# A change to a kernel

A Trainium2 kernel in raw Bass. Each change is traced through the code before it is run; then its result is given, and at the end why.

## The inputs

From the reference program:

~~~python
D_MODEL = 1024
BATCH = 1
SEQ = 256
DEPTH = 1
M_HEADS = 4
M_DQK = 128
M_DV = 128
M_CHUNK = 64
CONV_W = 4
F_HEADS = 8
F_DH = 64
Q_BLOCK = 128
N_EXPERTS = 32
TOP_K = 4
D_FF = D_MODEL
SWIGLU_ALPHA = 1.702
SWIGLU_LIMIT = 7.0
MOE_BLOCK = 256
DN_ALPHA = (2.0 * DEPTH) ** 0.25
DN_BETA = (8.0 * DEPTH) ** -0.25
LN_EPS = 1e-5
M_W = M_HEADS * M_DV
F_W = F_HEADS * F_DH
MQK_W = 2 * M_HEADS * M_DQK
MQK_OFF = 0
MV_OFF = MQK_OFF + MQK_W
MO_OFF = MV_OFF + M_W
MI_OFF = MO_OFF + M_W
MF_OFF = MI_OFF + M_HEADS
FQ_OFF = MF_OFF + M_HEADS
FK_OFF = FQ_OFF + F_W
FV_OFF = FK_OFF + F_W
FF_OFF = FV_OFF + F_W
GM_OFF = FF_OFF + F_HEADS
GF_OFF = GM_OFF + D_MODEL
IN_COLS = GF_OFF + D_MODEL
SPLIT_IDX = (MV_OFF, MO_OFF, MI_OFF, MF_OFF, FQ_OFF, FK_OFF, FV_OFF, FF_OFF, GM_OFF, GF_OFF)
kernel_name = "hybrid_mlstm_fox_moe_deepnorm"
_drawn_inputs = setup_inputs
def setup_inputs(seed: int = 0) -> dict:
    key = jax.random.key(seed)
    ks = jax.random.split(key, 20)
    L, D, E, F = DEPTH, D_MODEL, N_EXPERTS, D_FF
    def nrm(k, shape, scale):
        return jax.random.normal(k, shape, jnp.float32) * scale
    col_scale = np.ones((IN_COLS,), np.float32)
    col_scale[MV_OFF:MV_OFF + M_W] = DN_BETA
    col_scale[FV_OFF:FV_OFF + F_W] = DN_BETA
    b_off = np.zeros((IN_COLS,), np.float32)
    b_off[MF_OFF:MF_OFF + M_HEADS] = np.linspace(3.0, 6.0, M_HEADS)
    b_off[FF_OFF:FF_OFF + F_HEADS] = np.linspace(1.0, 5.0, F_HEADS)
    x = nrm(ks[0], (BATCH, SEQ, D), 1.0)
    w_in = nrm(ks[1], (L, D, IN_COLS), D ** -0.5) * jnp.asarray(col_scale)
    b_in = nrm(ks[2], (L, IN_COLS), 0.02) + jnp.asarray(b_off)
    m_conv_w = nrm(ks[3], (L, CONV_W, MQK_W), CONV_W ** -0.5)
    m_conv_b = nrm(ks[4], (L, MQK_W), 0.02)
    m_norm_g = 1.0 + nrm(ks[5], (L, M_W), 0.02)
    w_bm = nrm(ks[6], (L, M_W, D), DN_BETA * M_W ** -0.5)
    w_bf = nrm(ks[7], (L, F_W, D), DN_BETA * F_W ** -0.5)
    w_o = nrm(ks[8], (L, D, D), DN_BETA * D ** -0.5)
    ln1_g = 1.0 + nrm(ks[9], (L, D), 0.02)
    ln1_b = nrm(ks[10], (L, D), 0.02)
    w_router = nrm(ks[11], (L, D, E), D ** -0.5)
    b_router = nrm(ks[12], (L, E), 0.01)
    w_gu = nrm(ks[13], (L, E, D, 2 * F), DN_BETA * D ** -0.5)
    b_gu = nrm(ks[14], (L, E, 2 * F), 0.02)
    w_dn = nrm(ks[15], (L, E, F, D), DN_BETA * F ** -0.5)
    b_dn = nrm(ks[16], (L, E, D), 0.02)
    ln2_g = 1.0 + nrm(ks[17], (L, D), 0.02)
    ln2_b = nrm(ks[18], (L, D), 0.02)
    return {"x": x, "w_in": w_in, "b_in": b_in, "m_conv_w": m_conv_w, "m_conv_b": m_conv_b,
            "m_norm_g": m_norm_g, "w_bm": w_bm, "w_bf": w_bf, "w_o": w_o,
            "ln1_g": ln1_g, "ln1_b": ln1_b, "w_router": w_router, "b_router": b_router,
            "w_gu": w_gu, "b_gu": b_gu, "w_dn": w_dn, "b_dn": b_dn,
            "ln2_g": ln2_g, "ln2_b": ln2_b}
def setup_inputs(seed=0):
    import zlib
    import numpy as np
    out = dict(_drawn_inputs(seed))
    spreads = {}
    factors = {'m_conv_b': 8.0,
     'm_norm_g': 31.057,
     'b_router': 6.943,
     'b_gu': 8.0,
     'b_dn': 6.31,
     'ln2_g': 23.808,
     'ln2_b': 24.01,
     'w_bf': 3.361}
    for name, (base, spread) in spreads.items():
        noise = np.random.default_rng([zlib.crc32(name.encode()), seed]).standard_normal(out[name].shape)
        drawn = base * np.exp(spread * noise) if base else spread * noise
        out[name] = __import__('jax').numpy.asarray(drawn.astype(out[name].dtype))
    for name, factor in factors.items():
        out[name] = (out[name] * factor).astype(out[name].dtype)
    return out
~~~

## The kernel

This version passes the check below. Parts that the changes do not touch are left out, as marked.

~~~python
from contextlib import ExitStack
import concourse.bass as bass
from concourse import mybir
F32 = mybir.dt.float32
BF16 = mybir.dt.bfloat16
F32R = mybir.dt.float32r
I32 = mybir.dt.int32
U32 = mybir.dt.uint32
ALU = mybir.AluOpType
ACT = mybir.ActivationFunctionType
AX = mybir.AxisListType
P = 128
D = 1024
T = 256
TT = T // P
KC = D // P
M_HEADS, M_D = 4, 128
F_HEADS, F_D = 8, 64
CONV_W = 4
E = 32
TOP_K = 4
D_FF = 1024
SLOTS = 64
MAX_ITEMS = T * TOP_K // SLOTS + E - 1
ITEMS = MAX_ITEMS + 1
GATHER_FIRST = 7
ALPHA = 2.0 ** 0.25
LN_EPS = 1e-5
SW_ALPHA, SW_LIMIT = 1.702, 7.0
NEG = -1e30
MQK, MV, MO, MI, MF, FQ, FK, FV, FF, GM, GF = 0, 1024, 1536, 2048, 2052, 2056, 2568, 3080, 3592, 3600, 4624
GROUPS = [MQK, MQK + 512, MV, FQ, FK, FV, MO, GM, GM + 512, GF, GF + 512]
TOKEN_MAJOR = {2, 5}
W_B0, W_B1, W_O0, W_O1, WO_MID = 11, 12, 13, 14, 15
RAW_REGIONS = 3
REGIONS = 6
RWORDS = KC * 512
ARENA = 9372
SLOT_WORDS = 2 * D_FF
SLOTS_E = 12
HALF = SLOTS_E // 2
THIRD = HALF * SLOT_WORDS
GU_SLOTS = KC
SPLITS = 4
TAIL = ["Y0", "Y1", "Y2", "O0", "Y3", "O1", "Y4", "O2", "Y5", "O3", "Y6", "Y7", "O4", "O5", "O6", "O7"]
TAIL_AT = 4 * len(GROUPS)
N_SPLIT = TAIL_AT + len(TAIL)
BLOCK_UNIT, BLOCK_BANK = [], []
# ... lines 49 to 55 left out
def tail_unit(name):
    return TAIL_AT + TAIL.index(name)
def last_unit(n):
    return 4 * n + 3 if n < 11 else tail_unit({W_B0: "Y3", W_B1: "Y7", W_O0: "O3", W_O1: "O7"}[n])
UNITS = [(1, [2 * u, 2 * u + 1]) for u in range(4)] + [(0, [0, 1, 2, 3]), (0, [4, 5, 6, 7])]
STEPS = [
# ... lines 62 to 64 left out
V_STEPS = [
# ... lines 66 to 68 left out
PARAM_ROWS = dict(mqk=0, mo=8, fq=12, fk=16, gm=20, gf=28, cw=36, cb=68, ng=76)
N_PARAM = 80
def build(nc, x, w_in, b_in, m_conv_w, m_conv_b, m_norm_g, w_bm, w_bf, w_o, ln1_g, ln1_b,
          w_router, b_router, w_gu, b_gu, w_dn, b_dn, ln2_g, ln2_b, out):
    with ExitStack() as ctx:
        def sb(name, shape, dt=F32):
            return ctx.enter_context(nc.sbuf_tensor(name, shape, dt))
        def sem(name):
            return ctx.enter_context(nc.semaphore(name))
        bank = [ctx.enter_context(nc.psum_tensor(f"bank{b}", [P, 512], F32)) for b in range(8)]
        with ExitStack() as early:
            early.enter_context(nc.sbuf_tensor("below_split", [P, 2 * THIRD], F32))
            split = early.enter_context(nc.sbuf_tensor("split", [P, THIRD], F32R))
        with ExitStack() as early:
            early.enter_context(nc.sbuf_tensor("below_heads", [P, THIRD - 4096], F32))
            heads_split = early.enter_context(nc.sbuf_tensor("heads_split", [P, 4096], F32R))
        ring = sb("ring", [P, 3 * THIRD])
        first = ring[:, 0:THIRD]
        arena = sb("arena", [P, ARENA])
        place, at = [first], [0]
        def parts(words, n, t):
            w = n * t
            return [words[:, k * w:(k + 1) * w].rearrange("p (b t) -> p b t", t=t) for k in range(2)]
        x_hi, x_lo = parts(split[:, 0:2 * KC * T], KC, T)
        y_hi, y_lo = x_hi, x_lo
        w_split = [split[:, 2 * KC * T + 2 * KC * P * k:2 * KC * T + 2 * KC * P * (k + 1)] for k in range(SPLITS)]
        wo_mid = sb("wo_mid", [P, 2 * D])
        hm_hi, hm_lo = parts(heads_split[:, 0:2048], 4, T)
        hf_hi, hf_lo = parts(heads_split[:, 2048:4096], 4, T)
        def region(n):
            o = THIRD + (n % RAW_REGIONS) * RWORDS
            return ring[:, o:o + RWORDS]
        def raw_pieces(k):
# ... lines 102 to 113 left out
        def split_pieces(k, part):
            w = w_split[k % SPLITS][:, part * KC * P:(part + 1) * KC * P]
            if k < TAIL_AT and k // 4 in TOKEN_MAJOR:
                return [w.rearrange("p (c n) -> p c n", n=512)]
            if k < TAIL_AT or TAIL[k - TAIL_AT][0] == "Y":
                return [w.rearrange("p (c n) -> p c n", n=P)]
            return [w]
        def slot(half, k):
            o = half % 3 * THIRD + k % HALF * SLOT_WORDS
            return ring[:, o:o + SLOT_WORDS]
        h = sb("h", [P, TT, D])
# ... lines 125 to 137 left out
        def take(words):
            at[0] += words
            return place[0][:, at[0] - words:at[0]]
        pt_words = take(6 * 512)
        PT = pt_words.rearrange("p (u n) -> p u n", n=512)
# ... lines 143 to 159 left out
        hfT = fqT
        assert at[0] == 4 * SLOT_WORDS
        qk = take(2048).rearrange("p (b t) -> p b t", t=T)
        fkz = take(2048).rearrange("p (b t) -> p b t", t=T)
        assert at[0] == THIRD
        place[0], at[0] = arena, 0
        ln_g, ln_b = wo_mid[:, 0:D], wo_mid[:, D:2 * D]
        moe_at = at[0]
        gm = take(2048).rearrange("p (b t) -> p b t", t=T)
        gf = take(2048).rearrange("p (b t) -> p b t", t=T)
        mo = take(1024).rearrange("p (b t) -> p b t", t=T)
        hmT = mo
        hT = gf
        moe_end, route_at = at[0], at[0]
        vm = take(TT * M_HEADS * (M_D + 1)).rearrange("p (a h d) -> p a h d", a=TT, h=M_HEADS)
        fv = take(TT * 512).rearrange("p (a n) -> p a n", a=TT)
# ... lines 176 to 178 left out
        row_mid = take(T).bitcast(BF16)
        route_end = at[0]
        rowpack = take(T)
        upad = take(2 * (T + 4)).rearrange("p (b t) -> p b t", b=2)
# ... lines 183 to 185 left out
        rrec = small[:, 64:96]
        msum = small[:, 96:128]
        hstat = small[:, 128:128 + 16]
        hrstd = small[:, 144:152]
        rden = small[:, 152:160]
        bn6 = small[:, 160:160 + 24]
        lstat = small[:, 184:184 + 4]
        lrstd = small[:, 188:190]
        colT = take(TT * 64).rearrange("p (a r) -> p a r", a=TT)
        em = take(8).rearrange("p (a h) -> p a h", a=TT)
        assert at[0] <= ARENA, at[0]
        at[0] = moe_at
        xgT = take(512).rearrange("p (c s) -> p c s", s=SLOTS)
        glu, sig, lin, half_act, act = (take(512) for _ in range(5))
        actT = take(512).rearrange("p (c s) -> p c s", s=P)
        ydn = take(512)
        pick = take(TT * SLOTS).rearrange("p (a s) -> p a s", a=TT)
        gated = take(TT * P).rearrange("p (a s) -> p a s", a=TT)
        gatedT = take(TT * P).rearrange("p (a t) -> p a t", a=TT)
        selb_w = take(SLOTS // 2)
        assert at[0] <= moe_end
        selb = selb_w.bitcast(BF16)[0:96, :]
        at[0] = route_at
        lg = take(TT * E).rearrange("p (a e) -> p a e", a=TT)
        br = take(E)
        top8 = take(TT * 8).rearrange("p (a k) -> p a k", a=TT)
        idx8 = take(TT * 8).rearrange("p (a k) -> p a k", a=TT)
        idxf = take(TT * 8).rearrange("p (a k) -> p a k", a=TT)
        ntop = take(2)
        gsum = take(2)
        mask = take(TT * E).rearrange("p (a e) -> p a e", a=TT)
        gexp = take(TT * E).rearrange("p (a e) -> p a e", a=TT)
        gpg = take(TT * 64).rearrange("p (a r) -> p a r", a=TT)
        gpgT = take(T).rearrange("p (a t) -> p a t", a=TT)[0:64]
        iota_e = take(E)
        iota_slot = take(SLOTS)
        iota_item = take(ITEMS)
        item_off = take(ITEMS)
        cnt = take(1)
        nb = take(1)
        st_col = take(1)
        start_sb = take(E)
        ownT = take(ITEMS)
        own = take(ITEMS)
        local = take(TT * ITEMS).rearrange("p (a i) -> p a i", a=TT)
        igate = take(TT * ITEMS).rearrange("p (a i) -> p a i", a=TT)
        slot1 = take(TT * E).rearrange("p (a e) -> p a e", a=TT)
        assert at[0] <= route_end, (at[0], route_end)
        mask3 = sb("mask3", [P, TT, 3, E], BF16)
        nbb = sb("nbb", [96, 1], BF16)
        nbB = sb("nbB", [32, P], BF16)
        table = upad.rearrange("p b t -> p (b t)")[0:1, :].bitcast(I32)
        items_end = table[:, 0:E + 1]
        last_item = table[:, E + 1:2 * E + 1]
        x_in = sem("x_in"); wg_in = sem("wg_in"); par_in = sem("par_in"); gb_in = sem("gb_in")
        bias_in = sem("bias_in"); vb_in = sem("vb_in"); wr_in = sem("wr_in"); br_in = sem("br_in")
        ln1_in = sem("ln1_in"); ln2_in = sem("ln2_in")
        blk_in = [sem(f"blk_in{n}") for n in range(16)]
        half_in = [sem(f"half_in{b}") for b in range(2)]
        hi_sb = sem("hi_sb"); lo_sb = sem("lo_sb"); unit_used = sem("unit_used")
        slot_in = [sem(f"slot_in{k}") for k in range(SLOTS_E)]
        out_done = sem("out_done")
        consts = sem("consts"); pool_chain = sem("pool_chain"); wg_zero = sem("wg_zero")
# ... lines 249 to 256 left out
        x_hi_sb = sem("x_hi_sb"); x_lo_sb = sem("x_lo_sb"); xT_a = sem("xT_a"); hf_hi_sb = sem("hf_hi_sb")
        hf_lo_sb = sem("hf_lo_sb"); hm_hi_sb = sem("hm_hi_sb"); hm_lo_sb = sem("hm_lo_sb"); par_sb = sem("par_sb"); u_sb = sem("u_sb"); qk_sb = sem("qk_sb")
        proj_sb = sem("proj_sb"); logexp = sem("logexp"); z_sb = sem("z_sb"); rows_sb = sem("rows_sb")
        col_sb = sem("col_sb"); em_sb = sem("em_sb"); row3_sb = sem("row3_sb"); conv_sb = sem("conv_sb"); tap_sb = sem("tap_sb"); csig = sem("csig")
        max_sb = sem("max_sb"); exp_sb = sem("exp_sb"); prob_sb = sem("prob_sb"); PT_sb = sem("PT_sb")
        hf_sb = sem("hf_sb"); dec_sb = sem("dec_sb"); ptm_sb = sem("ptm_sb"); num_sb = sem("num_sb")
        hvar = sem("hvar"); heads_stat = sem("heads_stat"); hstd = sem("hstd"); hn_sb = sem("hn_sb"); gates_sig = sem("gates_sig"); hm_sb = sem("hm_sb")
        y_sb = sem("y_sb"); y_sum = sem("y_sum"); y_hi_sb = sem("y_hi_sb"); var1 = sem("var1"); std1 = sem("std1"); h1_sb = sem("h1_sb")
        hT_a = sem("hT_a"); lgmax = sem("lgmax"); gexp_sb = sem("gexp_sb")
        mask_sb = sem("mask_sb"); nb_sb = sem("nb_sb"); gpg_sb = sem("gpg_sb"); gpgT_sb = sem("gpgT_sb"); own_sb = sem("own_sb")
        tables = sem("tables")
        v_chain = sem("v_chain"); a_chain = sem("a_chain")
        pick_sb = sem("pick_sb"); gated_sb = sem("gated_sb"); selb_sb = sem("selb_sb")
        glu_sb = sem("glu_sb"); sig_sb = sem("sig_sb"); act_sb = sem("act_sb"); moe_v = sem("moe_v")
        xg_sb = sem("xg_sb"); actT_sb = sem("actT_sb"); gatedT_sb = sem("gatedT_sb"); ydn_sb = sem("ydn_sb")
        var2 = sem("var2"); std2 = sem("std2"); fin_sb = sem("fin_sb")
        def chunks(w):
            return w.rearrange("(c p) n -> p c n", p=P)
        def rows(v):
            return v.rearrange("(r p) -> r p", p=P)
        win = w_in[0]
        bin_ = b_in[0]
        block = ctx.enter_context(nc.Block())
        @block.sync
        def _(sp):
            for tt in range(TT):
                sp.dma_start(h[:, tt, :], x[0, tt * P:(tt + 1) * P, :]).then_inc(x_in, 16)
            def load_block(n):
                if n == WO_MID:
                    sp.dma_start(wo_mid[:, :].rearrange("p (c n) -> p c n", n=D), chunks(w_o[0][512:768, :])).then_inc(blk_in[n], 16)
                elif n == W_O1:
# ... lines 288 to 325 left out
            def load_when_split(n):
                sp.wait_ge(lo_sb, last_unit(n - RAW_REGIONS) + 1)
                load_block(n)
# ... lines 329 to 333 left out
            sp.dma_start(br, b_router[0:1, :].to_broadcast([P, E])).then_inc(br_in, 16)
            def load_slot(k, e, half):
                dst = slot(half, k)
                if k < GU_SLOTS:
                    src = w_gu[0, e, k * P:(k + 1) * P, :] if isinstance(e, int) else \
                        w_gu[0][bass.ds(e, 1), k * P:(k + 1) * P, :].rearrange("a p n -> p (a n)")
                    sp.dma_start(dst, src).then_inc(slot_in[k], 16)
                else:
                    f0 = (k - GU_SLOTS) * 2 * P
                    src = chunks(w_dn[0, e, f0:f0 + 2 * P, :]) if isinstance(e, int) else \
                        w_dn[0][bass.ds(e, 1), f0:f0 + 2 * P, :].rearrange("a (c p) n -> p (a c) n", p=P)
                    sp.dma_start(dst.rearrange("p (c n) -> p c n", n=D), src).then_inc(slot_in[k], 16)
# ... lines 346 to 371 left out
            sp.wait_ge(tables, 1)
            def load_half(e, loaded, first, half, e_last):
                last = sp.value_load(last_item[0:1, bass.ds(e_last, 1)], min_val=0, max_val=MAX_ITEMS - 1)
                for k in range(first, first + HALF):
                    sp.wait_ge(slot_in[k], loaded)
                for k in range(first, first + HALF):
                    sp.wait_ge(released, last * SLOTS_E + ((k + HALF) % SLOTS_E + 1))
                    load_slot(k, e, half)
# ... lines 380 to 394 left out
            def link(ins):
                count[0] += 1
                ins.then_inc(pool_chain, 1)
                pool.wait_ge(pool_chain, count[0])
# ... lines 399 to 455 left out
        def _(pe):
            def transposes(src, banks, done, idn=ident):
                for g in range(4):
                    for c in range(2):
                        for tt in range(TT):
                            last = pe.transpose(bank[banks[g]][:, (c * TT + tt) * P:(c * TT + tt + 1) * P],
                                                src[:, tt, (2 * g + c) * P:(2 * g + c + 1) * P], idn[:, :])
                    last.then_inc(done, 1)
            def keep_busy(n, b):
                for _ in range(n):
                    pe.matmul(bank[b][:, 0:P], identb[:, :], ones_b[:, :], start=True, stop=True)
# ... lines 467 to 469 left out
            def product(out, stationary, moving, start, stop):
                (s_hi, s_lo), (m_hi, m_lo) = stationary, moving
                pe.matmul(out, s_hi, m_hi, start=start, stop=False)
                pe.matmul(out, s_hi, m_lo, start=False, stop=False)
                return pe.matmul(out, s_lo, m_hi, start=False, stop=stop)
# ... lines 475 to 536 left out
            def turn(u):
                pe.wait_ge(prob_sb, u + 1)
                if u >= 2:
                    pe.wait_ge(PT_sb, u - 1)
                for j in range(4):
                    last = pe.transpose(bank[4 + u % 2][:, j * P:(j + 1) * P], pr[:, u % 2, j * P:(j + 1) * P], ident[:, :])
                last.then_inc(T_ps, 1)
# ... lines 544 to 557 left out
            def decay(hd):
# ... lines 559 to 568 left out
                pe.matmul(bank[3][:, 0:T], qk[:, 4 + hd, 0:P], qk[:, hd, :], start=True, stop=True)
                pe.matmul(bank[3][:, T:T + P], qk[:, 4 + hd, P:T], qk[:, hd, P:T], start=True, stop=True).then_inc(B_ps, 1)
            def numerators(hd):
                pe.wait_ge(ptm_sb, hd + 1)
                if hd < 2:
                    pe.wait_ge(PT_sb, 5 + hd)
                if hd >= 2:
                    pe.wait_ge(num_sb, hd - 1)
                o = bank[4 + hd % 2]
                w = ptm[:, hd % 2, :]
                pe.matmul(o[:, 0:M_D + 1], w[:, 0:P], vm[:, 0, hd, :], start=True, stop=True)
                pe.matmul(o[:, T:T + M_D + 1], w[:, P:T], vm[:, 0, hd, :], start=True, stop=False)
                pe.matmul(o[:, T:T + M_D + 1], w[:, T:T + P], vm[:, 1, hd, :], start=False, stop=True).then_inc(N_ps, 1)
            kinds = {"S": scores, "T": turn, "V": values, "B": decay, "N": numerators}
            for k, steps in enumerate(STEPS):
# ... lines 584 to 609 left out
            def mix(c, tt, j):
                w = [split_pieces(tail_unit(f"O{c}"), part)[0][:, j * 512:(j + 1) * 512] for part in range(2)]
                return product(bank[2 * tt + j][:, :], [y[:, c, tt * P:(tt + 1) * P] for y in (y_hi, y_lo)], w,
                               c == 0, c == KC - 1)
            def mix_both(c):
                if c == 0:
                    pe.wait_ge(proj_sb, 32)
                    pe.wait_ge(hm_sb, 2)
                pe.wait_ge(lo_sb, tail_unit(f"O{c}") + 1)
                pe.wait_ge(y_sb, c + 1)
                for tt in range(TT):
                    for j in range(2):
                        last = mix(c, tt, j)
                last.then_inc(unit_used, 1)
# ... lines 624 to 654 left out
            def open_sums(tt):
                for j in range(2):
                    pe.matmul(bank[4 + 2 * tt + j][:, :], aident[:, :], h[:, tt, j * 512:(j + 1) * 512],
                              start=True, stop=False, skip_group_check=True)
            open_sums(0)
            keep_busy(10, 2)
            for tt in range(TT):
                pe.wait_ge(mask_sb, tt + 1)
                pe.matmul(bank[3][0:96, 0:1], mask3[:, tt, :, :].rearrange("p g e -> p (g e)"), ones_b[:, 0:1],
                          start=(tt == 0), stop=(tt == TT - 1)).then_inc(cnt_ps, 1)
            pe.matmul(bank[2][:, 0:E], below[:, :], mask3[:, 0, 0, :], start=True, stop=True)
            pe.matmul(bank[2][:, E:2 * E], ones_b[:, :], mask3[:, 0, 0, :], start=True, stop=False)
            pe.matmul(bank[2][:, E:2 * E], below[:, :], mask3[:, 1, 0, :], start=False, stop=True).then_inc(cnt_ps, 1)
            open_sums(1)
            keep_busy(6, 0)
            pe.wait_ge(nb_sb, 1)
            pe.matmul(bank[1][0:96, 1:2], upto3[:, :, :].rearrange("p g e -> p (g e)"), nbb[0:32, :], start=True, stop=True)
            pe.matmul(bank[3][0:1, 0:E], nbb[0:32, :], upto3[:, 0, :], start=True, stop=True)
            pe.matmul(bank[0][:, 0:E], nbB[:, :], start64[:, :], start=True, stop=True).then_inc(end_ps, 1)
            keep_busy(6, 2)
            pe.wait_ge(gpg_sb, 1)
# ... lines 676 to 681 left out
            for tt in range(TT):
                pe.matmul(bank[1][:, tt * ITEMS:(tt + 1) * ITEMS], gpgT[0:32, tt, :], own[0:32, :], start=True, stop=True)
                last = pe.matmul(bank[2][:, tt * ITEMS:(tt + 1) * ITEMS], gpgT[32:64, tt, :], own[32:64, :],
                                 start=True, stop=True)
            last.then_inc(item_ps, 1)
            def gather(chunks=range(KC)):
                for c in chunks:
                    for tt in range(TT):
                        last = pe.matmul(bank[3][:, c * SLOTS:(c + 1) * SLOTS], h[:, tt, c * P:(c + 1) * P],
                                         pick[:, tt, :], start=(tt == 0), stop=(tt == TT - 1))
                if chunks[-1] == KC - 1:
                    last.then_inc(xg_ps, 1)
            def scatter(tile_done=None):
                for tt in range(TT):
                    for j in range(2):
                        last = pe.matmul(bank[4 + 2 * tt + j][:, :], gatedT[64 * j:64 * j + 64, tt, :],
                                         ydn[64 * j:64 * j + 64, :], start=False, stop=False, skip_group_check=True)
                    if tile_done is not None:
                        last.then_inc(tile_done, 1)
            pe.wait_ge(tables, 1)
            n = pe.value_load(items_end[0:1, E:E + 1], min_val=E, max_val=MAX_ITEMS)
            keep_busy(20, 3)
            pe.wait_ge(pick_sb, 1)
            gather()
            pe.wait_ge(xg_ps, 1)
            keep_busy(12, 0)
            def expert(e, third):
                begin, end = (pe.value_load(items_end[0:1, bass.ds(e + k, 1)], min_val=k, max_val=MAX_ITEMS) for k in range(2))
                with pe.Fori(begin, end) as i:
                    pe.wait_ge(xg_sb, i + 1)
                    pe.wait_ge(actT_sb, i + 1)
                    pe.wait_ge(gatedT_sb, i + 1)
                    for k in range(GU_SLOTS):
                        if k == GU_SLOTS // 2:
                            pe.wait_ge(ydn_sb, i + 1)
                            scatter()
                        pe.wait_ge(slot_in[k], e * 16 + 16)
                        for b in range(2):
                            for j in range(2):
                                o = D_FF * b + 512 * j
                                last = pe.matmul(bank[b][64 * j:64 * j + 64, :], xgT[:, k, :], slot(2 * third + k // HALF, k)[:, o:o + 512],
                                                 start=(k == 0), stop=(k == GU_SLOTS - 1))
                        last.then_inc(released, 1)
                        if k == GU_SLOTS - 2:
                            pe.wait_ge(selb_sb, i + 1)
                            for b in range(2):
                                for j in range(2):
                                    o = D_FF * b + 512 * j
                                    pe.matmul(bank[b][64 * j:64 * j + 64, :], selb, bias3[:, o:o + 512],
                                              start=False, stop=False)
                    pe.wait_ge(pick_sb, i + 2)
                    gather(range(GATHER_FIRST))
                    pe.wait_ge(act_sb, i + 1)
                    for q in range(4):
                        last = pe.transpose(bank[0][:, q * P:(q + 1) * P], act[:, q * P:(q + 1) * P], ident[:, :])
                    last.then_inc(tr_ps, 1)
                    gather(range(GATHER_FIRST, KC))
                    pe.wait_ge(gated_sb, i + 1)
                    for tt in range(TT):
                        last = pe.transpose(bank[1][:, tt * P:(tt + 1) * P], gated[:, tt, :], ident[:, :])
                    last.then_inc(gates_ps, 1)
                    for j in range(2):
                        o = 2 * D + 512 * j
                        pe.matmul(bank[2][64 * j:64 * j + 64, :], selb, bias3[:, o:o + 512], start=True, stop=False)
                    pe.wait_ge(actT_sb, i + 2)
                    for k in range(GU_SLOTS, SLOTS_E):
                        pe.wait_ge(slot_in[k], e * 16 + 16)
                        for c in range(2):
                            f = 2 * (k - GU_SLOTS) + c
                            for j in range(2):
                                last = pe.matmul(bank[2][64 * j:64 * j + 64, :],
                                                 actT[:, f % 4, 64 * (f // 4):64 * (f // 4) + 64],
                                                 slot(2 * third + k // HALF, k)[:, c * D + 512 * j:c * D + 512 * j + 512],
                                                 start=False, stop=(f == KC - 1))
                        last.then_inc(released, 1)
            with pe.Fori(0, E // 3) as t:
                for step in range(3):
                    expert(t * 3 + step, step)
            for e in range(E - E % 3, E):
                expert(e, e % 3)
            pe.wait_ge(ydn_sb, n + 1)
            scatter(final_ps)
        @block.scalar
        def _(sc):
            count = [0]
            def link(ins):
                count[0] += 1
                ins.then_inc(a_chain, 1)
                sc.wait_ge(a_chain, count[0])
            def split_high(k):
                n, pieces = raw_pieces(k)
                if n == 0:
                    sc.wait_ge(half_in[k // 2], 16)
                elif k == TAIL_AT or raw_pieces(k - 1)[0] != n:
                    sc.wait_ge(blk_in[n], 32 if n in (W_B0, W_B1) else 16)
                if k >= SPLITS:
                    sc.wait_ge(unit_used, k - SPLITS + 1)
                for src, dst in zip(pieces, split_pieces(k, 0)):
                    last = sc.copy(dst, src)
                last.then_inc(hi_sb, 1)
            for g in range(4):
                sc.wait_ge(xT_ps, g + 1)
                sc.copy(x_hi[:, 2 * g:2 * g + 2, :], bank[4 + g][:, :].rearrange("p (c t) -> p c t", t=T)).then_inc(x_hi_sb, 1)
                if g % 2:
                    split_high(g // 2)
            for g in range(4):
                sc.wait_ge(x_lo_sb, g + 1)
                sc.copy(hT[:, 2 * g:2 * g + 2, :], bank[4 + g][:, :].rearrange("p (c t) -> p c t", t=T)).then_inc(xT_a, 1)
            for k in range(2, SPLITS):
                split_high(k)
            def conv_sigmoid(b):
                sc.wait_ge(conv_sb, b + 1)
                if b >= 2:
                    sc.wait_ge(qk_sb, b - 1)
                sc.activation(sg_c[:, b % 2, :], cv[:, b % 2, :], ACT.Sigmoid).then_inc(csig, 1)
# ... lines 797 to 824 left out
            def softmax_exp(u):
                tt, heads = UNITS[u]
                n = (tt + 1) * P
                sc.wait_ge(max_sb, u + 1)
                if u >= 2:
                    sc.wait_ge(T_ps, u - 1)
                for j in range(len(heads)):
                    last = sc.activation(pr[:, u % 2, j * n:(j + 1) * n], bank[2 + u % 2][:, j * n:(j + 1) * n], ACT.Exp,
                                         bias=negmax[:, 4 * u + j:4 * u + j + 1],
                                         accum_out=rsum[:, 4 * u + j:4 * u + j + 1])
                last.then_inc(exp_sb, 1)
            def decay_exp(hd):
                sc.wait_ge(B_ps, hd + 1)
                if hd >= 2:
                    sc.wait_ge(ptm_sb, hd - 1)
                for s, (o, n) in enumerate(((0, T), (T, P))):
                    sc.activation(dec[:, hd % 2, o:o + n], bank[2][:, o:o + n], ACT.Exp,
                                  bias=colT[:, s, hd:hd + 1]).then_inc(dec_sb, 1)
            def open_gate(g, blocks):
                sc.wait_ge(proj_sb, blocks)
                sc.activation(g, g, ACT.Sigmoid).then_inc(gates_sig, 1)
            for k, steps in enumerate(STEPS):
# ... lines 847 to 854 left out
                if k == 17:
                    for b in range(2):
                        sc.wait_ge(hm_sb, b + 1)
                        sc.copy(hm_hi[:, 2 * b:2 * b + 2, :], hmT[:, 2 * b:2 * b + 2, :]).then_inc(hm_hi_sb, 1)
                split_high(24 + k + SPLITS)
                if k == 13:
                    sc.wait_ge(hf_sb, 4)
                    sc.copy(hf_hi, hfT).then_inc(hf_hi_sb, 1)
                    open_gate(mo, 16)
                if k == 14:
# ... lines 865 to 870 left out
            for t, name in enumerate(TAIL):
                if t + SPLITS < len(TAIL):
                    split_high(TAIL_AT + t + SPLITS)
                if name[0] == "Y":
                    f = int(name[1])
                    sc.wait_ge(y_sum, f + 1)
                    sc.copy(y_hi[:, f, :], gm[:, f, :]).then_inc(y_hi_sb, 1)
            def first_std(tt):
                sc.wait_ge(var1, tt + 1)
                sc.activation(lrstd[:, tt:tt + 1], lrstd[:, tt:tt + 1], ACT.Sqrt).then_inc(std1, 1)
            first_std(0)
            for tt in range(TT):
                for g in range(2):
                    sc.wait_ge(hT_ps, 2 * tt + g + 1)
                    sc.copy(hT[:, 4 * g:4 * g + 4, tt * P:(tt + 1) * P],
                            bank[4 + 2 * tt + g][:, :].rearrange("p (c t) -> p c t", t=P)).then_inc(hT_a, 1)
                if tt == 0:
                    first_std(1)
            for tt in range(TT):
                sc.wait_ge(lgmax, tt + 1)
                sc.activation(gexp[:, tt, :], lg[:, tt, :], ACT.Exp, bias=ntop[:, tt:tt + 1]).then_inc(gexp_sb, 1)
            sc.wait_ge(tables, 1)
            n = sc.value_load(items_end[0:1, E:E + 1], min_val=E, max_val=MAX_ITEMS)
            def take_tokens():
                sc.copy(xgT, bank[3][:, :].rearrange("p (c s) -> p c s", s=SLOTS)).then_inc(xg_sb, 1)
            sc.wait_ge(xg_ps, 1)
            take_tokens()
            with sc.Fori(0, n) as i:
                sc.wait_ge(glu_sb, i + 1)
                sc.activation(sig, glu, ACT.Sigmoid, scale=SW_ALPHA).then_inc(sig_sb, 1)
                sc.wait_ge(xg_ps, i + 2)
                take_tokens()
                sc.wait_ge(gates_ps, i + 1)
                sc.copy(gatedT, bank[1][:, 0:T].rearrange("p (a t) -> p a t", a=TT)).then_inc(gatedT_sb, 1)
                sc.wait_ge(released, i * SLOTS_E + SLOTS_E)
                sc.copy(ydn, bank[2][:, :]).then_inc(ydn_sb, 1)
            for tt in range(TT):
                sc.wait_ge(var2, tt + 1)
                sc.activation(lrstd[:, tt:tt + 1], lrstd[:, tt:tt + 1], ACT.Sqrt).then_inc(std2, 1)
        @block.vector
        def _(v):
            count = [0]
            def link(ins):
                count[0] += 1
                ins.then_inc(v_chain, 1)
                v.wait_ge(v_chain, count[0])
            def split_low(k):
                v.wait_ge(hi_sb, k + 1)
                for src, hi, lo in zip(raw_pieces(k)[1], split_pieces(k, 0), split_pieces(k, 1)):
                    last = v.tensor_tensor(lo, src, hi.bitcast(F32), ALU.subtract)
                last.then_inc(lo_sb, 1)
            for g in range(4):
                v.wait_ge(x_hi_sb, g + 1)
                v.tensor_tensor(x_lo[:, 2 * g:2 * g + 2, :], bank[4 + g][:, :].rearrange("p (c t) -> p c t", t=T),
                                x_hi[:, 2 * g:2 * g + 2, :].bitcast(F32), ALU.subtract).then_inc(x_lo_sb, 1)
                if g % 2:
                    split_low(g // 2)
# ... lines 928 to 933 left out
            def gate_inputs():
                v.wait_ge(gate_ps, 1)
                v.wait_ge(gb_in, 48)
                link(v.tensor_scalar(z, bank[2][0:64, 0:T], gbias[0:64, :], None, ALU.add))
                v.scalar_tensor_tensor(out=ln1p, in0=z, scalar=-1.0, in1=z, op0=ALU.mult, op1=ALU.min).then_inc(z_sb, 1)
                v.tensor_scalar(gate_in[0:4, :], bank[2][64:68, 0:T], gbias[64:68, :], None, ALU.add)
            def gate_rows(step):
                if step == 0:
                    v.wait_ge(logexp, 1)
                    link(v.scalar_tensor_tensor(out=logf, in0=z, scalar=0.0, in1=ln1p, op0=ALU.min, op1=ALU.subtract))
                    v.wait_ge(consts, 2)
                    link(v.tensor_tensor_scan(z, ones256, logf, 0.0, ALU.mult, ALU.add))
                else:
                    link(v.tensor_tensor(rowpack[0:4, :], gate_in[0:4, :], z[0:4, :], ALU.subtract))
                    link(v.tensor_tensor_scan(ln1p[0:4, :], rowpack[0:4, :], rowpack[0:4, :], 0.0, ALU.max, ALU.max))
                    v.tensor_scalar(rowM[0:4, :], ln1p[0:4, :], -1.0, None, ALU.mult)
                    v.scalar_tensor_tensor(out=rowpack[32:36, :], in0=z[0:4, :], scalar=-1.0, in1=ln1p[0:4, :],
                                           op0=ALU.mult, op1=ALU.subtract)
                    v.tensor_scalar(rowF[0:8, :], z[32:40, :], -1.0, None, ALU.mult).then_inc(rows_sb, 1)
            def row_parts(step):
                if step == 0:
                    v.wait_ge(rows_sb, 1)
                    link(v.tensor_copy(row3[0:8, :], rows_MF[0:8, :]))
                    link(v.tensor_tensor(rows_MF[0:8, :], rows_MF[0:8, :], row3[0:8, :], ALU.subtract))
                    link(v.tensor_copy(row_mid[0:8, :], rows_MF[0:8, :]))
                else:
                    v.tensor_copy(row3[32:40, :], row_mid[0:8, :])
                    link(v.tensor_tensor(rows_MF[0:8, :], rows_MF[0:8, :], row_mid[0:8, :], ALU.subtract))
                    v.tensor_copy(row3[64:72, :], rows_MF[0:8, :]).then_inc(row3_sb, 1)
            def conv(b):
                v.wait_ge(tap_sb, b + 1)
                cw = PARAM_ROWS["cw"]
                u, o = upad[:, b % 2, :], cv[:, b % 2, :]
                for j in range(1, CONV_W):
                    w = param[:, cw + 8 * j + b:cw + 8 * j + b + 1]
                    last = v.scalar_tensor_tensor(out=o, in0=u[:, j:j + T], scalar=w, in1=o, op0=ALU.mult, op1=ALU.add)
                    if j < CONV_W - 1:
                        link(last)
                last.then_inc(conv_sb, 1)
            def silu(b):
                v.wait_ge(csig, b + 1)
                v.scalar_tensor_tensor(out=qk[:, b, :], in0=cv[:, b % 2, :], scalar=1.0 if b < 4 else M_D ** -0.5,
                                       in1=sg_c[:, b % 2, :], op0=ALU.mult, op1=ALU.mult).then_inc(qk_sb, 1)
# ... lines 977 to 982 left out
            for k in range(8, 24):
# ... lines 984 to 993 left out
                elif 16 <= k < 20:
                    for j in range(2):
                        r = slice(64 * j, 64 * j + 64)
                        last = v.tensor_scalar(fkz[r, 2 * b + j, :], bank[b % 2][r, 0:T], param[r, 16 + b:17 + b], None, ALU.add)
                    last.then_inc(proj_sb, 1)
# ... lines 999 to 1011 left out
            def row_max(u):
                tt, heads = UNITS[u]
                k = len(heads)
                v.wait_ge(S_ps, u + 1)
                link(v.tensor_reduce(negmax[:, 4 * u:4 * u + k],
                                     bank[2 + u % 2][:, :].rearrange("p (k n) -> p k n", k=k), AX.X, ALU.max))
                v.tensor_scalar(negmax[:, 4 * u:4 * u + k], negmax[:, 4 * u:4 * u + k], -1.0, None, ALU.mult).then_inc(max_sb, 1)
            def normalise(u):
                tt, heads = UNITS[u]
                k = len(heads)
                v.wait_ge(exp_sb, u + 1)
                r = rrec[:, 4 * u:4 * u + k]
                link(v.reciprocal(r, rsum[:, 4 * u:4 * u + k]))
                pp = pr[:, u % 2, :].rearrange("p (k n) -> p k n", k=k)
                v.tensor_tensor(pp, pp, r.unsqueeze(2).to_broadcast([P, k, 512 // k]), ALU.mult).then_inc(prob_sb, 1)
            def take_turned(u):
                v.wait_ge(T_ps, u + 1)
                if u == 0:
                    v.wait_ge(bias3_done, 1)
                v.tensor_copy(PT[:, u, :], bank[4 + u % 2][:, :]).then_inc(PT_sb, 1)
            def take_values(pair):
                v.wait_ge(V_ps, pair + 1)
                v.tensor_copy(hfT[:, pair, :], bank[6 + pair % 2][:, 0:T]).then_inc(hf_sb, 1)
            def weigh(hd):
                v.wait_ge(dec_sb, 2 * hd + 2)
                if hd >= 2:
                    v.wait_ge(N_ps, hd - 1)
                v.tensor_tensor(ptm[:, hd % 2, :], bank[3][:, 0:384], dec[:, hd % 2, :], ALU.mult).then_inc(ptm_sb, 1)
# ... lines 1040 to 1063 left out
            for k, steps in enumerate(V_STEPS):
# ... lines 1065 to 1079 left out
                if k == 18:
                    for b in range(2):
                        v.wait_ge(hm_hi_sb, b + 1)
                        v.tensor_tensor(hm_lo[:, 2 * b:2 * b + 2, :], hmT[:, 2 * b:2 * b + 2, :],
                                        hm_hi[:, 2 * b:2 * b + 2, :].bitcast(F32), ALU.subtract).then_inc(hm_lo_sb, 1)
                v.wait_ge(unit_used, 24 + k + 1)
                v.tensor_scalar(dest[k], bank[k % 2][:, 0:T], param[:, pcol[k]:pcol[k] + 1], None, ALU.add).then_inc(proj_sb, 1)
# ... lines 1087 to 1089 left out
                if k == 13:
                    v.wait_ge(hstd, 1)
                    link(v.reciprocal(hrstd, hrstd))
                    for tt in range(TT):
                        for hd in range(M_HEADS):
                            j = tt * M_HEADS + hd
                            last = v.tensor_scalar(hml[:, tt, hd, :], hml[:, tt, hd, :], hstat[:, 2 * j:2 * j + 1],
                                                   hrstd[:, j:j + 1], ALU.subtract, ALU.mult)
                    last.then_inc(hn_sb, 1)
                if k == 15:
                    v.wait_ge(hf_hi_sb, 1)
                    v.tensor_tensor(hf_lo, hfT, hf_hi.bitcast(F32), ALU.subtract).then_inc(hf_lo_sb, 1)
            def merge(f):
                v.wait_ge(unit_used, tail_unit(f"Y{f}") + 1)
                v.wait_ge(gates_sig, 5 if f >= 4 else 4)
                v.tensor_tensor(gm[:, f, :], bank[4 + f % 2][:, 0:T], gm[:, f, :], ALU.mult)
                link(v.tensor_tensor(gf[:, f, :], bank[6 + f % 2][:, 0:T], gf[:, f, :], ALU.mult))
                v.tensor_tensor(gm[:, f, :], gm[:, f, :], gf[:, f, :], ALU.add).then_inc(y_sum, 1)
            def merge_low(f):
                v.wait_ge(y_hi_sb, f + 1)
                v.tensor_tensor(y_lo[:, f, :], gm[:, f, :], y_hi[:, f, :].bitcast(F32), ALU.subtract).then_inc(y_sb, 1)
            for t, name in enumerate(TAIL):
                if name[0] == "Y":
# ... lines 1113 to 1117 left out
            for tt in range(TT):
# ... lines 1119 to 1128 left out
                link(v.scalar_tensor_tensor(out=h[:, tt, :], in0=h[:, tt, :], scalar=lstat[:, 2 * tt:2 * tt + 1], in1=ln_g,
                                            op0=ALU.subtract, op1=ALU.mult))
                v.wait_ge(std1, tt + 1)
                link(v.reciprocal(lrstd[:, tt:tt + 1], lrstd[:, tt:tt + 1]))
                for j in range(2):
                    cols = slice(j * 512, (j + 1) * 512)
                    v.scalar_tensor_tensor(out=h[:, tt, cols], in0=h[:, tt, cols], scalar=lrstd[:, tt:tt + 1],
                                           in1=ln_b[:, cols], op0=ALU.mult, op1=ALU.add).then_inc(h1_sb, 1)
# ... lines 1137 to 1168 left out
            link(v.tensor_copy(cnt[0:96, :], bank[1][0:96, 1:2]))
            link(v.tensor_tensor(st_col[0:96, :], cnt[0:96, :], nb[0:96, :], ALU.subtract))
            link(v.tensor_scalar(ownT[0:96, :], iota_item[0:96, :], cnt[0:96, :], None, ALU.is_lt))
            v.scalar_tensor_tensor(out=own[0:96, :], in0=iota_item[0:96, :], scalar=st_col[0:96, :],
# ... lines 1173 to 1179 left out
            link(v.tensor_tensor(local, bank[1][:, 0:TT * ITEMS].rearrange("p (a i) -> p a i", a=TT),
                                 item_off.unsqueeze(1).to_broadcast([P, TT, ITEMS]), ALU.subtract))
            def pick_tokens(i):
                for tt in range(TT):
                    last = v.tensor_scalar(pick[:, tt, :], iota_slot, local[:, tt, bass.ds(i, 1)], None, ALU.is_equal)
                last.then_inc(pick_sb, 1)
            def gate_tokens(i):
                for tt in range(TT):
                    for j in range(2):
                        last = v.tensor_scalar(gated[:, tt, 64 * j:64 * j + 64], iota_slot, local[:, tt, bass.ds(i, 1)],
                                               igate[:, tt, bass.ds(i, 1)], ALU.is_equal, ALU.mult)
                last.then_inc(gated_sb, 1)
            def select_bias(i):
                v.tensor_scalar(selb, ones_b[0:96, 0:SLOTS], own[0:96, bass.ds(i, 1)], None, ALU.mult).then_inc(selb_sb, 1)
            v.wait_ge(own_sb, 1)
            v.wait_ge(tables, 1)
            n = v.value_load(items_end[0:1, E:E + 1], min_val=E, max_val=MAX_ITEMS)
            pick_tokens(0)
            link(v.tensor_copy(igate, bank[2][:, 0:TT * ITEMS].rearrange("p (a i) -> p a i", a=TT)))
            gate_tokens(0)
            select_bias(0)
            v.memset(ydn, 0.0).then_inc(ydn_sb, 1)
            v.memset(gatedT, 0.0).then_inc(gatedT_sb, 1)
            v.memset(actT, 0.0).then_inc(actT_sb, 1)
            with v.Fori(0, n) as i:
                v.wait_ge(xg_ps, i + 1)
                pick_tokens(i + 1)
                v.wait_ge(released, i * SLOTS_E + GU_SLOTS)
                v.tensor_scalar(glu, bank[0][:, :], SW_LIMIT, None, ALU.min).then_inc(glu_sb, 1)
                v.tensor_scalar(lin, bank[1][:, :], SW_LIMIT, -SW_LIMIT, ALU.min, ALU.max).then_inc(moe_v, 1)
                v.wait_ge(moe_v, i * 2 + 1)
                v.scalar_tensor_tensor(out=half_act, in0=lin, scalar=1.0, in1=glu, op0=ALU.add, op1=ALU.mult).then_inc(moe_v, 1)
                v.wait_ge(moe_v, i * 2 + 2)
                v.wait_ge(sig_sb, i + 1)
                v.tensor_tensor(act, half_act, sig, ALU.mult).then_inc(act_sb, 1)
                v.wait_ge(tr_ps, i + 1)
                v.tensor_copy(actT, bank[0][:, :].rearrange("p (c s) -> p c s", s=P)).then_inc(actT_sb, 1)
                v.wait_ge(gates_ps, i + 1)
                gate_tokens(i + 1)
                v.wait_ge(released, i * SLOTS_E + SLOTS_E)
                select_bias(i + 1)
            def second_statistics(tt):
                v.wait_ge(final_ps, tt + 1)
                for j in range(2):
                    last = v.bn_stats(bn6[:, 12 * tt + 6 * j:12 * tt + 6 * j + 6], bank[4 + 2 * tt + j][:, :])
                link(last)
                link(v.bn_aggr(lstat[:, 2 * tt:2 * tt + 2], bn6[:, 12 * tt:12 * tt + 12]))
                v.tensor_scalar(lrstd[:, tt:tt + 1], lstat[:, 2 * tt + 1:2 * tt + 2], LN_EPS, None, ALU.add).then_inc(var2, 1)
            def second_norm(tt):
                for j in range(2):
                    cols = slice(j * 512, (j + 1) * 512)
                    last = v.scalar_tensor_tensor(out=h[:, tt, cols], in0=bank[4 + 2 * tt + j][:, :],
                                                  scalar=lstat[:, 2 * tt:2 * tt + 1], in1=ln_g[:, cols],
                                                  op0=ALU.subtract, op1=ALU.mult)
                link(last)
                v.wait_ge(std2, tt + 1)
                link(v.reciprocal(lrstd[:, tt:tt + 1], lrstd[:, tt:tt + 1]))
                for j in range(2):
                    cols = slice(j * 512, (j + 1) * 512)
                    v.scalar_tensor_tensor(out=h[:, tt, cols], in0=h[:, tt, cols], scalar=lrstd[:, tt:tt + 1],
                                           in1=ln_b[:, cols], op0=ALU.mult, op1=ALU.add).then_inc(fin_sb, 1)
# ... lines 1241 to 1244 left out
NAMES = ["x", "w_in", "b_in", "m_conv_w", "m_conv_b", "m_norm_g", "w_bm", "w_bf", "w_o", "ln1_g", "ln1_b",
         "w_router", "b_router", "w_gu", "b_gu", "w_dn", "b_dn", "ln2_g", "ln2_b"]
def kernel(**inputs):
    import concourse.bacc as bacc
    import numpy as np
    from concourse.bass_utils import run_bass_kernel_spmd
    nc = bacc.Bacc("TRN2", target_bir_lowering=False, num_devices=1)
    arrays, args = {}, {}
    for name in NAMES:
        a = np.ascontiguousarray(inputs[name])
        arrays[f"in_{name}"] = a
        args[name] = nc.dram_tensor(f"in_{name}", a.shape, mybir.dt.from_np(a.dtype), kind="ExternalInput").ap()
    out = nc.dram_tensor("out_h", (1, T, D), F32, kind="ExternalOutput").ap()
# ... lines 1258 to 1261 left out
~~~

## The check

Each version is built for the chip and then run in the instruction-level simulator with its race detector on. The run must end, and the outputs must be finite and agree with the reference within bounds. A version can fail by a data race, a semaphore race, a deadlock, NaN or inf, wrong values, a read of memory that it has not written, or a refusal by the build. The simulator fills memory that was never written with NaN and refuses most reads of bytes that still belong to an earlier tile. The race detector takes semaphore waits and drains, with what follows from them, as order. Queue order serves between TensorE's matmuls and transposes, except in the row-tile case below; on another engine it does not order a compute instruction's write after an earlier compute instruction's read, whatever the distance. It also counts as data races, when nothing orders them, two engines on one PSUM bank and 32-partition quadrant, reads included; two matmuls from different row tiles of one tiling mode into one bank and quadrant; and two Pool instructions in which different Q7 cores both read or both write the same 16 partitions, the cores being counted from each operand's start partition. A wait on an engine's compute instruction covers its earlier compute instructions. Most reads of SBUF or PSUM bytes last written under another tensor's name are refused, padding included.

## Change 1, to the kernel above

~~~diff
--- before.py
+++ after.py
@@ -82,6 +82,9 @@
         with ExitStack() as early:
             early.enter_context(nc.sbuf_tensor("below_heads", [P, THIRD - 4096], F32))
             heads_split = early.enter_context(nc.sbuf_tensor("heads_split", [P, 4096], F32R))
+        with ExitStack() as early:
+            early.enter_context(nc.sbuf_tensor("below_arena", [P, 3 * THIRD], F32))
+            arena_split = early.enter_context(nc.sbuf_tensor("arena_split", [P, ARENA], F32R))
         ring = sb("ring", [P, 3 * THIRD])
         first = ring[:, 0:THIRD]
         arena = sb("arena", [P, ARENA])
@@ -198,10 +201,12 @@
         xgT = take(512).rearrange("p (c s) -> p c s", s=SLOTS)
         glu, sig, lin, half_act, act = (take(512) for _ in range(5))
         actT = take(512).rearrange("p (c s) -> p c s", s=P)
-        ydn = take(512)
+        ydn_hi = arena_split[:, at[0]:at[0] + 512]
+        take(512)
         pick = take(TT * SLOTS).rearrange("p (a s) -> p a s", a=TT)
         gated = take(TT * P).rearrange("p (a s) -> p a s", a=TT)
-        gatedT = take(TT * P).rearrange("p (a t) -> p a t", a=TT)
+        gatedT_hi = arena_split[:, at[0]:at[0] + TT * P].rearrange("p (a t) -> p a t", a=TT)
+        take(TT * P)
         selb_w = take(SLOTS // 2)
         assert at[0] <= moe_end
         selb = selb_w.bitcast(BF16)[0:96, :]
@@ -230,6 +235,9 @@
         local = take(TT * ITEMS).rearrange("p (a i) -> p a i", a=TT)
         igate = take(TT * ITEMS).rearrange("p (a i) -> p a i", a=TT)
         slot1 = take(TT * E).rearrange("p (a e) -> p a e", a=TT)
+        ydn_lo = arena_split[:, at[0]:at[0] + 512]
+        gatedT_lo = arena_split[:, at[0] + 512:at[0] + 512 + TT * P].rearrange("p (a t) -> p a t", a=TT)
+        take(512 + TT * P)
         assert at[0] <= route_end, (at[0], route_end)
         mask3 = sb("mask3", [P, TT, 3, E], BF16)
         nbb = sb("nbb", [96, 1], BF16)
@@ -269,6 +277,7 @@
         pick_sb = sem("pick_sb"); gated_sb = sem("gated_sb"); selb_sb = sem("selb_sb")
         glu_sb = sem("glu_sb"); sig_sb = sem("sig_sb"); act_sb = sem("act_sb"); moe_v = sem("moe_v")
         xg_sb = sem("xg_sb"); actT_sb = sem("actT_sb"); gatedT_sb = sem("gatedT_sb"); ydn_sb = sem("ydn_sb")
+        gatedT_lo_sb = sem("gatedT_lo_sb"); ydn_lo_sb = sem("ydn_lo_sb")
         var2 = sem("var2"); std2 = sem("std2"); fin_sb = sem("fin_sb")
         def chunks(w):
             return w.rearrange("(c p) n -> p c n", p=P)
@@ -694,8 +703,10 @@
             def scatter(tile_done=None):
                 for tt in range(TT):
                     for j in range(2):
-                        last = pe.matmul(bank[4 + 2 * tt + j][:, :], gatedT[64 * j:64 * j + 64, tt, :],
-                                         ydn[64 * j:64 * j + 64, :], start=False, stop=False, skip_group_check=True)
+                        half = slice(64 * j, 64 * j + 64)
+                        for g, y in ((gatedT_hi, ydn_hi), (gatedT_hi, ydn_lo), (gatedT_lo, ydn_hi)):
+                            last = pe.matmul(bank[4 + 2 * tt + j][:, :], g[half, tt, :], y[half, :],
+                                             start=False, stop=False, skip_group_check=True)
                     if tile_done is not None:
                         last.then_inc(tile_done, 1)
             pe.wait_ge(tables, 1)
@@ -710,10 +721,10 @@
                 with pe.Fori(begin, end) as i:
                     pe.wait_ge(xg_sb, i + 1)
                     pe.wait_ge(actT_sb, i + 1)
-                    pe.wait_ge(gatedT_sb, i + 1)
+                    pe.wait_ge(gatedT_lo_sb, i + 1)
                     for k in range(GU_SLOTS):
                         if k == GU_SLOTS // 2:
-                            pe.wait_ge(ydn_sb, i + 1)
+                            pe.wait_ge(ydn_lo_sb, i + 1)
                             scatter()
                         pe.wait_ge(slot_in[k], e * 16 + 16)
                         for b in range(2):
@@ -759,7 +770,7 @@
                     expert(t * 3 + step, step)
             for e in range(E - E % 3, E):
                 expert(e, e % 3)
-            pe.wait_ge(ydn_sb, n + 1)
+            pe.wait_ge(ydn_lo_sb, n + 1)
             scatter(final_ps)
         @block.scalar
         def _(sc):
@@ -901,9 +912,9 @@
                 sc.wait_ge(xg_ps, i + 2)
                 take_tokens()
                 sc.wait_ge(gates_ps, i + 1)
-                sc.copy(gatedT, bank[1][:, 0:T].rearrange("p (a t) -> p a t", a=TT)).then_inc(gatedT_sb, 1)
+                sc.copy(gatedT_hi, bank[1][:, 0:T].rearrange("p (a t) -> p a t", a=TT)).then_inc(gatedT_sb, 1)
                 sc.wait_ge(released, i * SLOTS_E + SLOTS_E)
-                sc.copy(ydn, bank[2][:, :]).then_inc(ydn_sb, 1)
+                sc.copy(ydn_hi, bank[2][:, :]).then_inc(ydn_sb, 1)
             for tt in range(TT):
                 sc.wait_ge(var2, tt + 1)
                 sc.activation(lrstd[:, tt:tt + 1], lrstd[:, tt:tt + 1], ACT.Sqrt).then_inc(std2, 1)
@@ -1198,9 +1209,13 @@
             link(v.tensor_copy(igate, bank[2][:, 0:TT * ITEMS].rearrange("p (a i) -> p a i", a=TT)))
             gate_tokens(0)
             select_bias(0)
-            v.memset(ydn, 0.0).then_inc(ydn_sb, 1)
-            v.memset(gatedT, 0.0).then_inc(gatedT_sb, 1)
             v.memset(actT, 0.0).then_inc(actT_sb, 1)
+            v.wait_ge(actT_sb, 1)
+            zeros = actT.rearrange("p c s -> p (c s)")
+            for rows_part, done in ((ydn_hi, ydn_sb), (ydn_lo, ydn_lo_sb)):
+                v.tensor_copy(rows_part, zeros).then_inc(done, 1)
+            for gates_part, done in ((gatedT_hi, gatedT_sb), (gatedT_lo, gatedT_lo_sb)):
+                v.tensor_copy(gates_part.rearrange("p a t -> p (a t)"), zeros[:, 0:TT * P]).then_inc(done, 1)
             with v.Fori(0, n) as i:
                 v.wait_ge(xg_ps, i + 1)
                 pick_tokens(i + 1)
@@ -1216,8 +1231,13 @@
                 v.tensor_copy(actT, bank[0][:, :].rearrange("p (c s) -> p c s", s=P)).then_inc(actT_sb, 1)
                 v.wait_ge(gates_ps, i + 1)
                 gate_tokens(i + 1)
+                v.wait_ge(gatedT_sb, i + 2)
+                v.tensor_tensor(gatedT_lo, bank[1][:, 0:T].rearrange("p (a t) -> p a t", a=TT), gatedT_hi.bitcast(F32),
+                                ALU.subtract).then_inc(gatedT_lo_sb, 1)
                 v.wait_ge(released, i * SLOTS_E + SLOTS_E)
                 select_bias(i + 1)
+                v.wait_ge(ydn_sb, i + 2)
+                v.tensor_tensor(ydn_lo, bank[2][:, :], ydn_hi.bitcast(F32), ALU.subtract).then_inc(ydn_lo_sb, 1)
             def second_statistics(tt):
                 v.wait_ge(final_ps, tt + 1)
                 for j in range(2):
~~~

### Trace

1. The diff, hunk by hunk.
 - Aliases: `below_arena` (3*THIRD words) and `arena_split` [P, ARENA] F32R, allocated then released before `ring` and `arena`.
 - MoE area: `ydn` becomes `ydn_hi` and `gatedT` becomes `gatedT_hi`, both views of `arena_split`; the `take` sizes are unchanged.
 - Route area: `ydn_lo` (512 words) and `gatedT_lo` (256 words) are added after `slot1`.
 - Semaphores: `gatedT_lo_sb` and `ydn_lo_sb` are new.
 - PE: `scatter` issues three F32R matmuls per (tt, j) into bank 4+2*tt+j; its waits move to the `_lo_sb` semaphores, the final one included.
 - ScalarE: the two copies write the hi views.
 - VectorE prologue: `actT` is zeroed first, then copied as zeros into the four parts.
 - VectorE loop: two subtracts, from bank 1 and bank 2.

2. Does `arena_split` lie on `arena`? THIRD = 6*2048 = 12288 words. `below_arena` takes 36864 words and is released with `arena_split`; `ring` then takes the same 36864 and `arena` follows. Both tensors are ARENA words of 4 bytes, so start, length and padding match. The peak does not grow past what `ring` and `arena` already take.

3. Offsets. In the MoE area: `xgT` 0–512, five buffers to 3072, `actT` 3072–3584, `ydn_hi` 3584–4096, `pick` to 4224, `gated` to 4480, `gatedT_hi` 4480–4736, `selb_w` to 4768. `moe_end` is 5120, so that assert holds.

4. Does the route area hold 768 more words? ITEMS = 48. Up to `slot1`: 64+32+48+2+2+64+64+128+256 = 660; `iota_e`, `iota_slot`, `iota_item`, `item_off` add 192 for 852; 3 columns and `start_sb` give 887; `ownT` and `own` 983; `local` and `igate` 1175; `slot1` 1239. With 768 the total is 2007. The printed part of the limit is `vm` 1032 + `fv` 1024 + `row_mid` 256 = 2312, before the left-out lines. The assert holds. `ydn_lo` is 6359–6871 and `gatedT_lo` 6871–7127.

5. What shared those bytes? `vm` ends at 6152 and `fv` covers 6152–7176, so both lo parts lie wholly in `fv`. Its last readers are the value products, in the left-out `values`; VectorE takes each result after `v.wait_ge(V_ps, pair + 1)`, long before the prologue. `gatedT_hi` and `ydn_hi` occupy the bytes that the earlier `memset`s wrote at this stage.

6. Is any byte read under the wrong name? Each of the four parts is filled on 128 partitions and all its columns through `arena_split` by the prologue `tensor_copy`s. Later writers and readers use the same views; `.bitcast(F32)` stays on that tensor. `zeros` is a view of `actT`, which `arena` wrote by `memset`. No old `ydn` or `gatedT` name remains in the printed code.

7. Prologue order. `v.memset(actT, 0.0)` raises `actT_sb` to 1 and `v.wait_ge(actT_sb, 1)` orders the reads of `zeros`. VectorE writes `actT` again in trip 0; is that ordered after the reads of `zeros`, given that its queue does not do it? PE waits `gatedT_lo_sb` ≥ 1, which the last of the four copies raises and which covers the earlier ones; then PE raises `tr_ps`, and VectorE waits `tr_ps` ≥ 1 before writing. A closed chain.

8. Trip 0 on PE: `gatedT_lo_sb` ≥ 1 is met by the prologue and covers `gatedT_hi`, `ydn_hi` and `ydn_lo` too. At k = 4 `ydn_lo_sb` ≥ 1 is met, and `scatter` multiplies zeros by zeros, so the open sums are unchanged. PE raises `gates_ps` to 1. ScalarE writes `gatedT_hi`, `gatedT_sb` = 2; VectorE, past `gate_tokens(1)`, meets `gatedT_sb` ≥ 2, subtracts, `gatedT_lo_sb` = 2. After `released` = 12 ScalarE writes `ydn_hi`, `ydn_sb` = 2; VectorE subtracts, `ydn_lo_sb` = 2.

9. Middle trip, i = 20: PE needs 21 on both lo semaphores, which is 1 + 20 trips. VectorE needs 22 on `gatedT_sb` and `ydn_sb`, which is 1 + 21 copies. Last: PE waits `ydn_lo_sb` ≥ n + 1, exactly the total. Nothing there names the gate parts, but the last `gatedT_lo` subtract is earlier on VectorE and itself followed `gatedT_sb`; the wait covers both.

10. Can the new VectorE waits form a cycle? ScalarE's `gatedT_hi` copy in trip i needs `sig` (after `glu_sb`), `xg_ps` ≥ i+2 and `gates_ps` ≥ i+1. PE's gather for it needs `pick_sb` ≥ i+2, raised at the top of VectorE's trip i. `ydn_hi` needs only `released`, whose PE work needs `actT_sb` ≥ i+2, raised before both new waits. All precede; no cycle.

11. Writes after reads. ScalarE's `gatedT_hi` write in trip i against VectorE's subtract of trip i−1: PE waited `gatedT_lo_sb` ≥ i+1, then raised `gates_ps`. The `ydn_hi` write: PE waited `ydn_lo_sb` ≥ i+1 at k = 4, before `released`. VectorE's lo writes follow `gates_ps` or `released`, after that trip's `scatter`.

12. PSUM banks. ScalarE and VectorE both read bank 1 and then bank 2. Could they overlap? `v.wait_ge(gatedT_sb, i + 2)` and `v.wait_ge(ydn_sb, i + 2)` place each VectorE read after ScalarE's. PE next writes bank 1 at k = 0 of the next trip, after `gatedT_lo_sb` ≥ i+2. It next writes bank 2 with the `selb` product, after the k = 4 `ydn_lo_sb` wait. Every collision is fenced.

13. Semaphore identity. `gatedT_sb` and `ydn_sb` have one VectorE increment, then ScalarE's. The first precedes ScalarE's through PE's lo wait; ScalarE's next increment needs the PE wait on VectorE's subtract, which follows VectorE's wait. The lo semaphores have one writer. No increment can stand in for another.

14. Matmul legality. Both operands are F32R, as in `product`; K = 64 at partitions 0 or 64 on both sides, 128 output partitions, 512 columns, one bank. Bank 4+2*tt+j receives 64-row products of one j only, so different 64-row tiles never share a bank; `open_sums` is full height. The Trainium skill states no rule against F32R with 64 rows. `start=False` adds, because `open_sums` began each bank with `start=True`.

15. VectorE operands: each subtract has one PSUM input, as the Trainium skill's PSUM page requires (a second would read as zeros), one SBUF input and an SBUF output, all starting at partition 0. Shapes are [P,2,128] and [P,512].

16. Values. hi·hi + hi·lo + lo·hi drops only lo·lo, and routing is already decided by then. The same split serves the projections, so the error stays small.

17. Weighing. No fault was found. The riskiest access is the new VectorE read of bank 1 beside ScalarE and the next trip's PE writes, closed by `v.wait_ge(gatedT_sb, i + 2)` and `pe.wait_ge(gatedT_lo_sb, i + 1)`. What remains is a builder rule on 64-row F32R products or an unseen line. The forecast is a pass.

Verdict before the run: it passes the check (chance of passing: 88 in 100).

### Result

The version passed the check.

## Why change 1 passed

A near version read memory that it had not written, or went out of bounds:

~~~text
RuntimeError: Attempt to read data for sbuf tensor arena_split (id: 11) accessed memory that's potentially conflicting with
  - arena (line 75, 
~~~

From that version to this one:

~~~diff
--- before.py
+++ after.py
@@ -203,9 +203,9 @@
         actT = take(512).rearrange("p (c s) -> p c s", s=P)
         ydn_hi = arena_split[:, at[0]:at[0] + 512]
-        ydn_words = take(512)
+        take(512)
         pick = take(TT * SLOTS).rearrange("p (a s) -> p a s", a=TT)
         gated = take(TT * P).rearrange("p (a s) -> p a s", a=TT)
         gatedT_hi = arena_split[:, at[0]:at[0] + TT * P].rearrange("p (a t) -> p a t", a=TT)
-        gatedT_words = take(TT * P)
+        take(TT * P)
         selb_w = take(SLOTS // 2)
         assert at[0] <= moe_end
@@ -238,5 +238,5 @@
         ydn_lo = arena_split[:, at[0]:at[0] + 512]
         gatedT_lo = arena_split[:, at[0] + 512:at[0] + 512 + TT * P].rearrange("p (a t) -> p a t", a=TT)
-        low_words = take(512 + TT * P)
+        take(512 + TT * P)
         assert at[0] <= route_end, (at[0], route_end)
         mask3 = sb("mask3", [P, TT, 3, E], BF16)
@@ -1210,9 +1210,11 @@
             gate_tokens(0)
             select_bias(0)
-            v.memset(ydn_words, 0.0).then_inc(ydn_sb, 1)
-            v.memset(low_words[:, 0:512], 0.0).then_inc(ydn_lo_sb, 1)
-            v.memset(gatedT_words, 0.0).then_inc(gatedT_sb, 1)
-            v.memset(low_words[:, 512:], 0.0).then_inc(gatedT_lo_sb, 1)
             v.memset(actT, 0.0).then_inc(actT_sb, 1)
+            v.wait_ge(actT_sb, 1)
+            zeros = actT.rearrange("p c s -> p (c s)")
+            for rows_part, done in ((ydn_hi, ydn_sb), (ydn_lo, ydn_lo_sb)):
+                v.tensor_copy(rows_part, zeros).then_inc(done, 1)
+            for gates_part, done in ((gatedT_hi, gatedT_sb), (gatedT_lo, gatedT_lo_sb)):
+                v.tensor_copy(gates_part.rearrange("p a t -> p (a t)"), zeros[:, 0:TT * P]).then_inc(done, 1)
             with v.Fori(0, n) as i:
                 v.wait_ge(xg_ps, i + 1)
~~~

The likeliest break was the first read through the new aliases. `scatter` runs at k = 4 of the first trip, before any trip has produced rows or gates. It then reads `ydn_hi`, `ydn_lo`, `gatedT_hi` and `gatedT_lo`, all views of `arena_split`, which lies on the same bytes as `arena`.

The rule that decides is the stated check: most reads of bytes last written under another tensor's name are refused. It comes from the check and the message, not from a skill page.

The passing version writes all four parts under their own name, by `v.tensor_copy(rows_part, zeros)` and its gate twin. The source `zeros` is a view of `actT`, which `arena` itself wrote, and `v.wait_ge(actT_sb, 1)` orders that read after the memset.

The near version zeroed the same words as `ydn_words`, `low_words` and `gatedT_words`, slices of `arena`. Its message names a read of `arena_split` against `arena`. The reader is likely the first `scatter`, though the printed message names no instruction. The bytes would have held zeros either way; a chip run of it is not run.

Per trip, `v.wait_ge(gatedT_sb, i + 2)` and `v.wait_ge(ydn_sb, i + 2)` put each new VectorE bank read, the two subtracts, after ScalarE's, and PE's waits on the `_lo_sb` semaphores keep its next writes to banks 1 and 2 behind them.

The trace in hindsight. The forecast was right, and step 6 decided it: each part is filled through `arena_split` by the prologue copies before any read, exactly where the near version failed. Step 17 ranked the bank 1 read as riskier than this alias, but step 12's closing of that read holds. The recounts agree: 1239 + 768 = 2007 words against at least 2312, `ydn_lo` at 6359–6871, `gatedT_lo` at 6871–7127, `fv` at 6152–7176. Step 5 rested partly on the left-out `values`, and step 14 on the absence of a rule for 64-row F32R products. The pass settles both for the builder and simulator, and step 16's error against the check's bounds; it settles nothing about the chip.

To carry over. When a buffer moves to a second tensor aliasing the same bytes, check that its initial fill, not only its loop writes, goes through the new name before the first read.
